# A change to a kernel

A Trainium2 kernel in Tile for eight cores. Each change is traced through the code before it is run; then its result is given, and at the end why.

## The reference

~~~python
import math
import jax, jax.numpy as jnp
from jax import lax
import numpy as np
D_MODEL = 1024
BATCH = 1
SEQ = 1024
DEPTH = 1
PLE_DIM = 256
N_DIFF_HEADS = 8
DIFF_HEAD_DIM = 64
DIFF_V_DIM = 2 * DIFF_HEAD_DIM
N_RET_HEADS = 4
RET_KEY_DIM = 128
RET_VAL_DIM = 2 * RET_KEY_DIM
D_FF = 4 * D_MODEL
Q_BLOCK = 128
RET_CHUNK = 128
EPS = 1e-6
DIFF_QK_W = N_DIFF_HEADS * 2 * DIFF_HEAD_DIM
DIFF_V_W = N_DIFF_HEADS * DIFF_V_DIM
RET_QK_W = N_RET_HEADS * RET_KEY_DIM
RET_V_W = N_RET_HEADS * RET_VAL_DIM
IN_SPLITS = (DIFF_QK_W, DIFF_QK_W, DIFF_V_W,
             RET_QK_W, RET_QK_W, RET_V_W, RET_V_W,
             D_MODEL, D_MODEL)
D_IN = sum(IN_SPLITS)
kernel_name = "hybrid_diffattn_retention_gated_block"
def rms_norm(x, g):
    xf = x.astype(jnp.float32)
    y = xf * lax.rsqrt(jnp.mean(xf * xf, axis=-1, keepdims=True) + EPS)
    return (y * g.astype(jnp.float32)).astype(x.dtype)
def alibi_slopes(n_heads):
    return 2.0 ** (-8.0 * jnp.arange(1, n_heads + 1, dtype=jnp.float32) / n_heads)
def diff_attention(q, k, v, lam):
    B, S, H, _, d = q.shape
    e = v.shape[-1]
    n_blocks = S // Q_BLOCK
    scale = d ** -0.5
    kpos = jnp.arange(S)
    slopes = alibi_slopes(H)[:, None, None, None]
    def block(i):
        start = i * Q_BLOCK
        qb = lax.dynamic_slice_in_dim(q, start, Q_BLOCK, axis=1)
        s = jnp.einsum('bqhcd,bkhcd->bhcqk', qb, k).astype(jnp.float32) * scale
        qpos = start + jnp.arange(Q_BLOCK)
        dist = (qpos[:, None] - kpos[None, :]).astype(jnp.float32)
        logits = jnp.where(dist >= 0, s - slopes * dist, -jnp.inf)
        probs = jax.nn.softmax(logits, axis=-1)
        a = probs[:, :, 0] - lam * probs[:, :, 1]
        return jnp.einsum('bhqk,bkhe->bqhe', a.astype(v.dtype), v)
    out = lax.map(block, jnp.arange(n_blocks))
    return out.transpose(1, 0, 2, 3, 4).reshape(B, S, H, e)
def retention(q, k, v):
    B, S, H, dk = q.shape
    dv = v.shape[-1]
    C = RET_CHUNK
    n_chunks = S // C
    dt = q.dtype
    log_gamma = jnp.log(1.0 - 2.0 ** (-5.0 - jnp.arange(H, dtype=jnp.float32)))
    pos = jnp.arange(C, dtype=jnp.float32)
    rel = pos[:, None] - pos[None, :]
    decay_intra = jnp.where(rel >= 0, jnp.exp(log_gamma[:, None, None] * rel), 0.0).astype(dt)
    q_decay = jnp.exp(log_gamma[None, :] * (pos[:, None] + 1.0)).astype(dt)
    k_decay = jnp.exp(log_gamma[:, None] * (C - 1.0 - pos[None, :])).astype(dt)
    chunk_decay = jnp.exp(log_gamma * C).astype(dt)
    k = k * (dk ** -0.5)
    to_chunks = lambda t: t.reshape(B, n_chunks, C, H, t.shape[-1]).transpose(1, 0, 2, 3, 4)
    qc, kc, vc = to_chunks(q), to_chunks(k), to_chunks(v)
    def step(R, inp):
        qi, ki, vi = inp
        s = jnp.einsum('bnhk,bmhk->bhnm', qi, ki) * decay_intra
        intra = jnp.einsum('bhnm,bmhv->bnhv', s, vi)
        cross = jnp.einsum('bnhk,bhkv->bnhv', qi, R) * q_decay[None, :, :, None]
        R_new = R * chunk_decay[None, :, None, None] + jnp.einsum('bmhk,bmhv,hm->bhkv', ki, vi, k_decay)
        return R_new, intra + cross
    R0 = jnp.zeros((B, H, dk, dv), dt)
    _, out = lax.scan(step, R0, (qc, kc, vc))
    return out.transpose(1, 0, 2, 3, 4).reshape(B, S, H, dv)
def setup_float32(seed: int = 0) -> dict:
    key = jax.random.key(0)
    ks = jax.random.split(key, 24)
    f32 = jnp.float32
    nrm = lambda k, shape, s: (jax.random.normal(k, shape, f32) * s)
    gain = lambda k, shape: 1.0 + 0.02 * jax.random.normal(k, shape, f32)
    L = DEPTH
    return {
        "x": nrm(ks[0], (BATCH, SEQ, D_MODEL), 1.0),
        "p": nrm(ks[1], (DEPTH, BATCH, SEQ, PLE_DIM), 1.0),
        "g_mix": gain(ks[2], (L, D_MODEL)),
        "w_in": nrm(ks[3], (L, D_MODEL, D_IN), D_MODEL ** -0.5),
        "lam_q1": nrm(ks[4], (L, DIFF_HEAD_DIM), 0.1),
        "lam_k1": nrm(ks[5], (L, DIFF_HEAD_DIM), 0.1),
        "lam_q2": nrm(ks[6], (L, DIFF_HEAD_DIM), 0.1),
        "lam_k2": nrm(ks[7], (L, DIFF_HEAD_DIM), 0.1),
        "g_diff_sub": gain(ks[8], (L, DIFF_V_DIM)),
        "g_ret_sub": gain(ks[9], (L, N_RET_HEADS, RET_VAL_DIM)),
        "w_branch_diff": nrm(ks[10], (L, DIFF_V_W, D_MODEL), DIFF_V_W ** -0.5),
        "w_branch_ret": nrm(ks[11], (L, RET_V_W, D_MODEL), RET_V_W ** -0.5),
        "w_out": nrm(ks[12], (L, D_MODEL, D_MODEL), D_MODEL ** -0.5),
        "g_mlp": gain(ks[13], (L, D_MODEL)),
        "w_ff1": nrm(ks[14], (L, D_MODEL, D_FF), D_MODEL ** -0.5),
        "w_ff2": nrm(ks[15], (L, D_FF, D_MODEL), D_FF ** -0.5),
        "g_ple": gain(ks[16], (L, D_MODEL)),
        "w_ple_gate": nrm(ks[17], (L, D_MODEL, D_MODEL), D_MODEL ** -0.5),
        "w_ple": nrm(ks[18], (L, PLE_DIM, D_MODEL), PLE_DIM ** -0.5),
        "g_final": gain(ks[19], (D_MODEL,)),
    }
def reference_float32(x, p, g_mix, w_in, lam_q1, lam_k1, lam_q2, lam_k2, g_diff_sub, g_ret_sub,
              w_branch_diff, w_branch_ret, w_out, g_mlp, w_ff1, w_ff2, g_ple, w_ple_gate,
              w_ple, g_final):
    B, S, _ = x.shape
    split_idx = list(np.cumsum(IN_SPLITS)[:-1])
    for i in range(DEPTH):
        h = rms_norm(x, g_mix[i])
        proj = h @ w_in[i]
        qa, ka, va, qr, kr, vr, gr, gate_a, gate_r = jnp.split(proj, split_idx, axis=-1)
        lam_init = 0.8 - 0.6 * math.exp(-0.3 * i)
        lam = (jnp.exp(jnp.sum(lam_q1[i] * lam_k1[i]).astype(jnp.float32))
               - jnp.exp(jnp.sum(lam_q2[i] * lam_k2[i]).astype(jnp.float32)) + lam_init)
        qa = qa.reshape(B, S, N_DIFF_HEADS, 2, DIFF_HEAD_DIM)
        ka = ka.reshape(B, S, N_DIFF_HEADS, 2, DIFF_HEAD_DIM)
        va = va.reshape(B, S, N_DIFF_HEADS, DIFF_V_DIM)
        ya = diff_attention(qa, ka, va, lam)
        ya = (rms_norm(ya, g_diff_sub[i]) * (1.0 - lam_init)).reshape(B, S, DIFF_V_W)
        qr = qr.reshape(B, S, N_RET_HEADS, RET_KEY_DIM)
        kr = kr.reshape(B, S, N_RET_HEADS, RET_KEY_DIM)
        vr = vr.reshape(B, S, N_RET_HEADS, RET_VAL_DIM)
        yr = rms_norm(retention(qr, kr, vr), g_ret_sub[i]).reshape(B, S, RET_V_W)
        yr = jax.nn.silu(gr) * yr
        mixed = (jax.nn.sigmoid(gate_a) * (ya @ w_branch_diff[i])
                 + jax.nn.sigmoid(gate_r) * (yr @ w_branch_ret[i]))
        x = x + mixed @ w_out[i]
        h2 = rms_norm(x, g_mlp[i])
        x = x + jnp.square(jax.nn.relu(h2 @ w_ff1[i])) @ w_ff2[i]
        gate_p = jax.nn.sigmoid(rms_norm(x, g_ple[i]) @ w_ple_gate[i])
        x = x + gate_p * (p[i] @ w_ple[i])
    return rms_norm(x, g_final)
_drawn_inputs = setup_float32
def setup_float32(seed=0):
    import zlib
    import numpy as np
    out = dict(_drawn_inputs(seed))
    spreads = {}
    factors = {'g_mix': 2.93,
     'lam_k1': 4.391,
     'lam_q2': 4.605,
     'g_diff_sub': 178.721,
     'g_ret_sub': 75.953,
     'g_mlp': 10.022,
     'g_ple': 200.0,
     'g_final': 22.994,
     'p': 8.0,
     'w_ple_gate': 8.0,
     'w_ple': 8.0}
    for name, (base, spread) in spreads.items():
        noise = np.random.default_rng([zlib.crc32(name.encode()), seed]).standard_normal(out[name].shape)
        drawn = base * np.exp(spread * noise) if base else spread * noise
        out[name] = __import__('jax').numpy.asarray(drawn.astype(out[name].dtype))
    for name, factor in factors.items():
        out[name] = (out[name] * factor).astype(out[name].dtype)
    return out
def setup_inputs():
    return {k: jnp.asarray(v).astype(jnp.bfloat16) for k, v in setup_float32(0).items()}
def reference(**inputs):
    out = reference_float32(**{k: v.astype(jnp.float32) for k, v in inputs.items()})
    return jax.tree.map(lambda v: v.astype(jnp.bfloat16), out)
~~~

## The kernel

This version passes the check below.

~~~python
import numpy as np
from contextlib import ExitStack
import concourse.bass as bass
import concourse.tile as tile
from concourse import mybir
from concourse.libnrt import PhysicalAddress, get_dma_mask_from_physical, logical_to_physical_core_id
F32 = mybir.dt.float32
F16 = mybir.dt.float16
BF16 = mybir.dt.bfloat16
ACT = mybir.ActivationFunctionType
ALU = mybir.AluOpType
GROUPS = [list(range(8))]
EPS = 1e-6
P = 128
NT = 8
def input_shard_spec():
    return {}
def _tables():
    f = np.float64
    ident = np.eye(P, dtype=np.float16)
    q = np.arange(P)[:, None].astype(f)
    u = np.arange(1024)[None, :].astype(f)
    bias = np.zeros((8, P, 1024), np.float16)
    for h in range(8):
        slope = 2.0 ** (-(h + 1))
        dist = q + 896 - u
        bias[h] = np.where(dist >= 0, -slope * dist, -60000.0).astype(np.float16)
    m = np.arange(P).astype(f)
    dm = np.zeros((8, P, P), np.float16)
    cst = np.zeros((8, P, 2), np.float32)
    qd = np.zeros((8, P, P), np.float32)
    for c in range(8):
        g = np.log(1.0 - 2.0 ** (-5.0 - (c // 2)))
        dm[c] = np.where(m[None, :] >= m[:, None], np.exp(-g * (m[:, None] + 1)), 0.0)
        cst[c, :, 0] = np.exp(g * (P - 1 - m))
        cst[c, :, 1] = np.exp(g * P)
        qd[c] = np.exp(g * (m + 1))[None, :]
    return ident, bias, dm, cst, qd
def kernel(tc, ins, outs):
    nc = tc.nc
    out = outs[0]
    ident_np, bias_np, dm_np, cst_np, qd_np = _tables()
    ident_d = nc.inline_tensor(ident_np, name="ident_tab")
    bias_d = nc.inline_tensor(bias_np, name="bias_tab")
    dm_d = nc.inline_tensor(dm_np, name="dm_tab")
    cst_d = nc.inline_tensor(cst_np, name="cst_tab")
    qd_d = nc.inline_tensor(qd_np, name="qd_tab")
    pid = nc.sync.partition_id()
    w_in = ins["w_in"]
    with ExitStack() as st:
        const = st.enter_context(tc.sbuf_pool(name="const", bufs=1))
        ring = st.enter_context(tc.sbuf_pool(name="ring", bufs=13))
        small = st.enter_context(tc.sbuf_pool(name="small", bufs=4))
        attn_stack = ExitStack()
        attn = attn_stack.enter_context(tc.sbuf_pool(name="attn", bufs=1))
        ps_stack = ExitStack()
        sps = ps_stack.enter_context(tc.psum_pool(name="sps", bufs=2))
        mm = ps_stack.enter_context(tc.psum_pool(name="mm", bufs=2))
        at = ps_stack.enter_context(tc.psum_pool(name="at", bufs=1))
        def slot(shape, dt=BF16):
            return ring.tile(shape, dt, name="w", tag="w")
        def load_cols(src):
            r = []
            for j in range(src.shape[1] // 512):
                t = slot([P, NT, 512])
                nc.sync.dma_start(out=t[:], in_=src[:, j * 512:(j + 1) * 512].rearrange("(k p) c -> p k c", p=P))
                r.append(t)
            return r
        def w_sec(dst, off):
            nc.sync.dma_start(
                out=dst, in_=w_in[0, :, bass.ds(off, P)].rearrange("(k p) c -> p k c", p=P)
            )
        head = pid // 2
        ident = const.tile([P, P], F16, name="ident")
        xs = [slot([P, 4, 1024]) for _ in range(2)]
        def load_x(t):
            nc.sync.dma_start(out=xs[t // 4][:, t % 4, :], in_=ins["x"][0, t * P:(t + 1) * P, :])
        load_x(0)
        load_x(1)
        grow = const.tile([40, P], BF16, name="grow")
        nc.sync.dma_start(out=ident[:], in_=ident_d[:, :])
        for j, n in enumerate(("g_mix", "g_mlp", "g_ple", "g_final", "g_ret_sub")):
            src = ins[n][:] if n == "g_final" else ins[n].rearrange("l h v -> (l h v)") if n == "g_ret_sub" else ins[n][0, :]
            nc.sync.dma_start(out=grow[j * 8:(j + 1) * 8, :], in_=src.rearrange("(k p) -> k p", p=P))
        load_x(2)
        load_x(3)
        wq = slot([P, NT, 384])
        w_sec(wq[:, :, 0:128], pid * 128)
        w_sec(wq[:, :, 128:256], pid * 128 + 1024)
        for t in range(4, 8):
            load_x(t)
        w_sec(wq[:, :, 256:384], pid * 128 + 2048)
        biasT = attn.tile([P, 1024], F16, name="biasT")
        nc.sync.dma_start(out=biasT[:], in_=bias_d[bass.ds(pid, 1), :, :].rearrange("o p f -> p (o f)"))
        lamt = const.tile([P, 4, 64], BF16, name="lamt")
        for j, n in enumerate(("lam_q1", "lam_k1", "lam_q2", "lam_k2")):
            nc.sync.dma_start(out=lamt[:, j, :], in_=ins[n][0, :].partition_broadcast(P))
        wr = slot([P, NT, 256])
        w_sec(wr[:, :, 0:128], head * 128 + 3072)
        w_sec(wr[:, :, 128:256], head * 128 + 3584)
        wv = slot([P, NT, 256])
        w_sec(wv[:, :, 0:128], pid * 128 + 4096)
        w_sec(wv[:, :, 128:256], pid * 128 + 5120)
        dmT = attn.tile([P, P], F16, name="dmT")
        nc.sync.dma_start(out=dmT[:], in_=dm_d[bass.ds(pid, 1), :, :].rearrange("o p f -> p (o f)"))
        qd = attn.tile([P, P], F32, name="qd")
        nc.sync.dma_start(out=qd[:], in_=qd_d[bass.ds(pid, 1), :, :].rearrange("o p f -> p (o f)"))
        cst = const.tile([P, 2], F32, name="cst")
        nc.sync.dma_start(out=cst[:], in_=cst_d[bass.ds(pid, 1), :, :].rearrange("o p f -> p (o f)"))
        kdec, cdec = cst[:, 0:1], cst[:, 1:2]
        gcol = const.tile([P, 1], BF16, name="gcol")
        nc.sync.dma_start(out=gcol[:], in_=ins["g_diff_sub"][0, :].rearrange("(p o) -> p o", o=1))
        hT = [ring.tile([P, NT, 512], F16, name="hT", tag="hT", bufs=2) for _ in range(2)]
        misc = slot([P, 4, 1024])
        xown, pown = misc[:, 2, :], misc[:, 3, 0:256]
        nc.sync.dma_start(out=xown, in_=ins["x"][0, bass.ds(pid * 128, 128), :])
        nc.sync.dma_start(out=pown, in_=ins["p"][0, 0, bass.ds(pid * 128, 128), :])
        wga = load_cols(w_in[0, :, 6144:7168])
        wgr = load_cols(w_in[0, :, 7168:8192])
        wpl = misc[:, 0:2, :]
        nc.sync.dma_start(out=wpl, in_=ins["w_ple"][0, :, :].rearrange("(k p) c -> p k c", p=P))
        wbr = load_cols(ins["w_branch_ret"][0, :, :])
        wbd = load_cols(ins["w_branch_diff"][0, :, :])
        wo = load_cols(ins["w_out"][0, :, :])
        wf1 = load_cols(ins["w_ff1"][0, :, :])
        wf2 = {}
        for b, fh in ((0, 0), (1, 0), (0, 1), (1, 1), (2, 0), (2, 1), (3, 0), (3, 1)):
            t = wf2[b, fh] = slot([P, 16, 256])
            nc.sync.dma_start(out=t[:], in_=ins["w_ff2"][0, fh * 2048:(fh + 1) * 2048, b * 256:(b + 1) * 256]
                              .rearrange("(k p) c -> p k c", p=P))
        wpg = load_cols(ins["w_ple_gate"][0, :, :])
        nc.scalar.preload_act_table_set("natural_log_exp_and_others")
        eps = const.tile([P, 3], F32, name="eps")
        for j, v in enumerate((EPS, EPS / 256, EPS / 65536)):
            nc.vector.memset(eps[:, j:j + 1], v)
        mhalf = const.tile([P, 1], F32, name="mhalf")
        nc.vector.memset(mhalf[:], -0.5)
        ones = const.tile([P, P], BF16, name="ones")
        nc.vector.memset(ones[:], 1.0)
        identb = const.tile([P, P], BF16, name="identb")
        nc.vector.tensor_copy(identb[:], ident[:])
        gc32 = const.tile([P, 1], F32, name="gc32")
        lprod = const.tile([P, 2, 64], F32, name="lprod")
        lsum = const.tile([P, 2], F32, name="lsum")
        lexp = const.tile([P, 2], F32, name="lexp")
        neglam = const.tile([P, 1], F32, name="neglam")
        gT = const.tile([P, 5, NT], F32, name="gT")
        pg = at.tile([P, 40], BF16, name="pg", tag="pa")
        nc.tensor.transpose(pg[:], grow[:], identb[0:40, 0:40])
        nc.vector.tensor_copy(gT[:], pg[:].rearrange("p (j k) -> p j k", k=NT))
        G_MLP, G_PLE, G_RET = 1.0 / 16, 1.0 / 256, 64.0
        nc.vector.tensor_scalar(gT[:, 1, :], gT[:, 1, :], G_MLP, None, ALU.mult)
        nc.vector.tensor_scalar(gT[:, 2, :], gT[:, 2, :], G_PLE, None, ALU.mult)
        X3 = 1.0 / 16
        nc.vector.tensor_scalar(gT[:, 4, :], gT[:, 4, :], G_RET, None, ALU.mult)
        def rstd_to(r, ss, n, scale=1.0):
            s2 = scale * scale
            nc.vector.tensor_scalar(r, ss, s2 / n, EPS * s2, ALU.mult, ALU.add)
            nc.gpsimd.tensor_tensor(r, r, mhalf[:, 0:r.shape[1]], ALU.pow)
        def rstd_wide(r, ss, n, j=0):
            nc.scalar.activation(r, ss, ACT.Ln, scale=(1.0, G_MLP ** 2, G_PLE ** 2)[j] / n, bias=eps[:, j:j + 1])
            nc.scalar.activation(r, r, ACT.Exp, scale=-0.5)
        def rstd_of(ss, n, name):
            r = small.tile([P, 1], F32, name=name)
            rstd_to(r[:], ss, n)
            return r
        qz = attn.tile([P, 2, 1024], F16, name="qz")
        nc.gpsimd.memset(qz[64:128, 0, :], 0.0)
        nc.gpsimd.memset(qz[0:64, 1, :], 0.0)
        kT = attn.tile([P, 1024], F16, name="kT")
        vv = attn.tile([P, NT, P], F16, name="vv")
        qrT = attn.tile([P, 1024], F16, name="qrT")
        krT = attn.tile([P, 1024], F16, name="krT")
        vr = attn.tile([P, NT, P], F16, name="vr")
        sil = attn.tile([P, 1024], F16, name="sil")
        def normed(xt, h):
            sq = attn.tile([P, 1024], BF16, name="sq", tag="sq", bufs=1)
            ss = small.tile([P, 1], F32, name="ss")
            nc.scalar.activation(sq[:], xt, ACT.Square, accum_out=ss[:])
            r = rstd_of(ss[:], 1024, "r")
            nc.vector.tensor_scalar(h, xt, r[:], None, ALU.mult)
        def h_pair():
            return attn.tile([P, 2, 1024], F16, name="h", tag="lg", bufs=3)
        def start(c):
            h2 = [h_pair() for _ in range(2)]
            hs = [h2[t // 2][:, t % 2, :] for t in range(4)]
            for t in range(4):
                normed(xs[c][:, t, :], hs[t])
            for k2 in range(4):
                pool, tag = ((mm, "mm"), (at, ("pa", "po")[k2 // 2]))[k2 % 2]
                pt = pool.tile([P, 2, 512], F16, name="pt", tag=tag)
                for k in range(2):
                    for t in range(4):
                        nc.tensor.transpose(pt[:, k, t * P:(t + 1) * P],
                                            hs[t][:, (k2 * 2 + k) * P:(k2 * 2 + k + 1) * P], ident[:])
                for k in range(2):
                    kk = k2 * 2 + k
                    if k2 % 2 == 0:
                        nc.vector.tensor_scalar(hT[c][:, kk, :], pt[:, k, :], gT[:, 0, kk:kk + 1], None, ALU.mult)
                    else:
                        nc.scalar.activation(hT[c][:, kk, :], pt[:, k, :], ACT.Copy, scale=gT[:, 0, kk:kk + 1])
        def projT(w, j, c):
            ps = mm.tile([P, 512], F32, name="ps", tag="mm")
            for k in range(NT):
                nc.tensor.matmul(ps[:], w[:, k, j * P:(j + 1) * P], hT[c][:, k, :],
                                 start=(k == 0), stop=(k == NT - 1))
            return ps
        def proj_attn(c):
            cs = slice(c * 512, (c + 1) * 512)
            ps = projT(wq, 0, c)
            nc.scalar.activation(qz[0:64, 0, cs], ps[0:64, :], ACT.Copy, scale=0.125)
            nc.vector.tensor_scalar(qz[64:128, 1, cs], ps[64:128, :], 0.125, None, ALU.mult)
            ps = projT(wq, 1, c)
            nc.scalar.copy(kT[:, cs], ps[:])
            ps = mm.tile([P, 4, P], F32, name="ps", tag="mm")
            for t in range(4):
                for k in range(NT):
                    nc.tensor.matmul(ps[:, t, :], hT[c][:, k, t * P:(t + 1) * P], wq[:, k, 256:384],
                                     start=(k == 0), stop=(k == NT - 1))
            nc.vector.tensor_copy(vv[:, c * 4:c * 4 + 4, :], ps[:])
        yaT = attn.tile([P, NT, P], F16, name="yaT")
        def att_scores(i):
            n = (i + 1) * P
            l2 = small.tile([P, 2], F32, name="l2")
            pexp = []
            for c in range(2):
                lg = attn.tile([P, 1024], F32, name="lg", tag="lg", bufs=3)
                last = 3.0e38
                for n0 in range(0, n, 512):
                    n1 = min(n, n0 + 512)
                    sc = sps.tile([P, 512], F32, name="sc", tag="sc")
                    nc.tensor.matmul(sc[:, :n1 - n0], qz[:, c, i * P:(i + 1) * P], kT[:, n0:n1], start=True, stop=True)
                    mx = small.tile([P, 1], F32, name="mx", bufs=6)
                    nc.vector.tensor_tensor_reduce(
                        out=lg[:, n0:n1], in0=sc[:, :n1 - n0], in1=biasT[:, 1024 - n + n0:1024 - n + n1], scale=-1.0,
                        scalar=last, op0=ALU.add, op1=ALU.min, accum_out=mx[:])
                    last = mx[:]
                pe = attn.tile([P, 1024], F16, name="pe", tag="pe", bufs=4)
                nc.scalar.activation(pe[:, :n], lg[:, :n], ACT.Exp, scale=-1.0, bias=mx[:], accum_out=l2[:, c:c + 1])
                pexp.append(pe)
            return pexp, l2
        def att_out(i, pexp, l2):
            n = (i + 1) * P
            rec = small.tile([P, 2], F32, name="rec")
            nc.vector.reciprocal(rec[:], l2[:])
            p0, p1 = pexp
            nc.vector.tensor_scalar(p0[:, :n], p0[:, :n], rec[:, 0:1], None, ALU.mult)
            nc.vector.tensor_scalar(p1[:, :n], p1[:, :n], rec[:, 1:2], neglam[:], ALU.mult, ALU.mult)
            nc.vector.tensor_tensor(p0[:, :n], p0[:, :n], p1[:, :n], ALU.add)
            aT = attn.tile([P, NT, P], F16, name="aT", tag="aT", bufs=2)
            pa = at.tile([P, NT, P], F16, name="pa", tag="pa")
            for k in range(i + 1):
                nc.tensor.transpose(pa[:, k, :], p0[:, k * P:(k + 1) * P], ident[:])
            nc.scalar.copy(aT[:, 0:i + 1, :], pa[:, 0:i + 1, :])
            po = at.tile([P, 2, P], F32, name="po", tag="po")
            for k in range(i + 1):
                nc.tensor.matmul(po[:, 0, :], vv[:, k, :], aT[:, k, :], start=(k == 0), stop=(k == i))
            sq2 = attn.tile([P, P], BF16, name="sq2", tag="sq2", bufs=2)
            nc.scalar.activation(sq2[:], po[:, 0, :], ACT.Square)
            nc.tensor.matmul(po[:, 1, :], ones[:], sq2[:], start=True, stop=True)
            rb = attn.tile([P, P], F32, name="rb", tag="rb", bufs=2)
            rstd_wide(rb[:], po[:, 1, :], 128)
            nc.vector.scalar_tensor_tensor(yaT[:, i, :], po[:, 0, :], gc32[:], rb[:], ALU.mult, ALU.mult)
        pend = []
        def attention(i):
            if i < NT:
                pend.append((i, *att_scores(i)))
            if i == NT or len(pend) > 1:
                att_out(*pend.pop(0))
        yrT = attn.tile([P, NT, P], F16, name="yrT")
        ssr = attn.tile([P, NT, P], F32, name="ssr")
        R = attn.tile([P, NT, P], F32, name="R")
        R16 = attn.tile([P, NT, P], F16, name="R16")
        def sigmoid(ps):
            e = attn.tile([P, 512], F32, name="e", tag="e", bufs=2)
            nc.scalar.activation(e[:], ps, ACT.Exp, scale=-1.0)
            nc.vector.tensor_scalar(e[:], e[:], 1.0e30, 1.0, ALU.min, ALU.add)
            nc.scalar.activation(e[:], e[:], ACT.Ln)
            return e
        def proj_ret(c):
            cs = slice(c * 512, (c + 1) * 512)
            ps = projT(wr, 0, c)
            nc.vector.tensor_tensor(qrT[:, cs].rearrange("p (j r) -> p j r", j=4), ps[:].rearrange("p (j r) -> p j r", j=4),
                                    qd[:].unsqueeze(1).broadcast_to([P, 4, P]), ALU.mult)
            ps = projT(wr, 1, c)
            nc.scalar.activation(krT[:, cs], ps[:], ACT.Copy, scale=float(128 ** -0.5))
            ps = mm.tile([P, 4, P], F32, name="ps", tag="mm")
            for t in range(4):
                for k in range(NT):
                    nc.tensor.matmul(ps[:, t, :], hT[c][:, k, t * P:(t + 1) * P], wv[:, k, 0:128],
                                     start=(k == 0), stop=(k == NT - 1))
            nc.scalar.copy(vr[:, c * 4:c * 4 + 4, :], ps[:])
            ps = projT(wv, 1, c)
            gr = attn.tile([P, 512], F16, name="gr", tag="gr", bufs=1)
            nc.vector.tensor_scalar(gr[:], ps[:], 1.0 / G_RET, None, ALU.mult)
            e = sigmoid(ps[:])
            nc.scalar.activation(e[:], e[:], ACT.Exp, scale=-1.0)
            nc.vector.tensor_tensor(sil[:, cs], gr[:], e[:], ALU.mult)
        def retention(c):
            ps = mm.tile([P, 4, P], F32, name="ps", tag="rt")
            pk = mm.tile([P, 4, P], F16, name="pk", tag="rt")
            for j in range(4):
                cs = slice((c * 4 + j) * P, (c * 4 + j + 1) * P)
                nc.tensor.matmul(ps[:, j, :], krT[:, cs], qrT[:, cs], start=True, stop=True)
            for j in range(4):
                cs = slice((c * 4 + j) * P, (c * 4 + j + 1) * P)
                nc.tensor.transpose(pk[:, j, :], krT[:, cs], ident[:])
            s16 = attn.tile([P, 4, P], F16, name="s16", tag="s16", bufs=2)
            nc.vector.tensor_tensor(s16[:], ps[:], dmT[:].unsqueeze(1).broadcast_to([P, 4, P]), ALU.mult)
            kd = attn.tile([P, 4, P], F16, name="kd", tag="kd", bufs=2)
            nc.scalar.activation(kd[:], pk[:], ACT.Copy, scale=kdec)
            pr = mm.tile([P, 4, P], F32, name="pr", tag="rt")
            for j in range(4):
                nc.tensor.matmul(pr[:, j, :], kd[:, j, :], vr[:, c * 4 + j, :], start=True, stop=True)
            for j in range(4):
                i = c * 4 + j
                if i == NT - 1:
                    break
                if i == 0:
                    nc.vector.tensor_copy(R[:, 1, :], pr[:, 0, :])
                else:
                    nc.vector.scalar_tensor_tensor(R[:, i + 1, :], R[:, i, :], cdec, pr[:, j, :], ALU.mult, ALU.add)
            rs = slice(c * 4 + 1, min(c * 4 + 5, NT))
            nc.scalar.copy(R16[:, rs, :], R[:, rs, :])
            po = mm.tile([P, 4, P], F32, name="po", tag="rt")
            for j in range(4):
                i = c * 4 + j
                cs = slice(i * P, (i + 1) * P)
                nc.tensor.matmul(po[:, j, :], vr[:, i, :], s16[:, j, :], start=True, stop=(i == 0))
                if i > 0:
                    nc.tensor.matmul(po[:, j, :], R16[:, i, :], qrT[:, cs], start=False, stop=True)
            c4 = slice(c * 4, c * 4 + 4)
            sq4 = attn.tile([P, 4, P], BF16, name="sq4", tag="sq4", bufs=2)
            nc.scalar.activation(sq4[:], po[:], ACT.Square)
            nc.vector.tensor_tensor(yrT[:, c4, :], po[:], sil[:, c * 512:(c + 1) * 512].rearrange("p (j r) -> p j r", j=4), ALU.mult)
            p2 = mm.tile([P, 4, P], F32, name="p2", tag="rt")
            nc.tensor.matmul(p2[:], ones[:], sq4[:], start=True, stop=True)
            nc.scalar.copy(ssr[:, c4, :], p2[:])
        def a2a(*pairs):
            with tc.collective(replica_groups=GROUPS, shared_outs=[d[:] for d, _ in pairs], sems=len(pairs)) as cc:
                for sem, (dst, src) in zip(cc.sems, pairs):
                    inc = cc.remote_dma_broadcast_einops(dst[:], src[:], remote_sem=sem, rearrange="R p S f -> S p R f")
                    cc.wait_inc(sem, inc, acquire=[dst[:]])
        xT = const.tile([P, NT, P], BF16, name="xT")
        hown = attn.tile([P, NT, P], F16, name="hown")
        xg = const.tile([P, NT, P], F16, name="xg")
        def own_rows():
            pt = mm.tile([P, NT, P], BF16, name="ptx", tag="rt")
            for k in range(NT):
                nc.tensor.transpose(pt[:, k, :], xown[:, k * P:(k + 1) * P], identb[:])
            nc.vector.tensor_copy(xT[:], pt[:])
            h = h_pair()[:, 0, :]
            normed(xown, h)
            pt = mm.tile([P, NT, P], F16, name="pth", tag="rt")
            for k in range(NT):
                nc.tensor.transpose(pt[:, k, :], h[:, k * P:(k + 1) * P], ident[:])
            nc.vector.tensor_tensor(hown[:], pt[:], gT[:, 0, :].unsqueeze(2).broadcast_to([P, NT, P]), ALU.mult)
            nc.gpsimd.tensor_tensor(xg[:], xT[:], gT[:, 1, :].unsqueeze(2).broadcast_to([P, NT, P]), ALU.mult)
        start(0)
        proj_attn(0)
        start(1)
        nc.vector.tensor_scalar(gc32[:], gcol[:], 0.8, None, ALU.mult)
        for j in range(2):
            nc.vector.tensor_tensor(lprod[:, j, :], lamt[:, 2 * j, :], lamt[:, 2 * j + 1, :], ALU.mult)
        nc.vector.reduce_sum(lsum[:], lprod[:], axis=mybir.AxisListType.X)
        nc.scalar.activation(lexp[:], lsum[:], ACT.Exp)
        nc.vector.scalar_tensor_tensor(neglam[:], lexp[:, 1:2], -0.2, lexp[:, 0:1], ALU.add, ALU.subtract)
        attention(0)
        attention(1)
        proj_attn(1)
        own_rows()
        attention(2)
        attention(3)
        proj_ret(0)
        retention(0)
        attention(4)
        proj_ret(1)
        attention(5)
        retention(1)
        attention(6)
        rxy = ring.tile([P, 2, NT, P], F16, name="rxy", tag="hT", bufs=2)
        ssA = ring.tile([P, NT, P], F32, name="ssA", tag="hT", bufs=2)
        yrR, yaA = rxy[:, 0], rxy[:, 1]
        a2a((yrR, yrT), (ssA, ssr))
        attention(7)
        attention(8)
        ssH = attn.tile([P, 4, P], F32, name="ssH", tag="lg", bufs=3)
        nc.vector.tensor_tensor(ssH[:], ssA[:, 0::2, :], ssA[:, 1::2, :], ALU.add)
        rstd_wide(ssH[:], ssH[:], 256)
        for k in range(NT):
            nc.vector.scalar_tensor_tensor(yrR[:, k, :], yrR[:, k, :], gT[:, 4, k:k + 1], ssH[:, k // 2, :], ALU.mult, ALU.mult)
        a2a((yaA, yaT))
        sg = const.tile([P, 2, NT, P], F16, name="sg")
        for a, w in enumerate((wga, wgr)):
            for hf in range(2):
                ps = mm.tile([P, 4, P], F32, name="ps", tag="mm")
                for j in range(4):
                    for k in range(NT):
                        nc.tensor.matmul(ps[:, j, :], w[hf][:, k, j * P:(j + 1) * P], hown[:, k, :],
                                         start=(k == 0), stop=(k == NT - 1))
                d = sg[:, a, hf * 4:hf * 4 + 4, :]
                e = sigmoid(ps[:].rearrange("p j r -> p (j r)"))
                nc.scalar.activation(d, e[:].rearrange("p (j r) -> p j r", j=4), ACT.Exp, scale=-1.0)
        p16 = attn.tile([P, 256], F16, name="p16")
        nc.vector.tensor_copy(p16[:], pown)
        ppt = mm.tile([P, 2, P], F16, name="ppt", tag="rt")
        for k in range(2):
            nc.tensor.transpose(ppt[:, k, :], p16[:, k * P:(k + 1) * P], ident[:])
        pT = attn.tile([P, 2, P], F16, name="pT")
        nc.vector.tensor_copy(pT[:], ppt[:])
        hp = const.tile([P, NT, P], F16, name="hp")
        for hf in range(2):
            ps = mm.tile([P, 4, P], F32, name="ps", tag="mm")
            for j in range(4):
                n = hf * 4 + j
                for k in range(2):
                    nc.tensor.matmul(ps[:, j, :], wpl[:, k, n * P:(n + 1) * P], pT[:, k, :], start=(k == 0), stop=(k == 1))
            nc.scalar.activation(hp[:, hf * 4:hf * 4 + 4, :], ps[:], ACT.Copy, scale=0.5 * X3)
        ps_stack.close()
        attn_stack.close()
        late = st.enter_context(tc.sbuf_pool(name="late", bufs=1, reuse_waits="tile"))
        rp = st.enter_context(tc.psum_pool(name="rp", bufs=8, reuse_waits="tile"))
        def bank():
            return rp.tile([P, 512], F32, name="b", tag="b")
        def stage(w, rhs, evict, ks=6):
            pss = [bank() for _ in range(4)]
            for lo, hi in ((0, ks), (ks, NT)):
                for n in range(4):
                    for k in range(lo, hi):
                        nc.tensor.matmul(pss[n][:, 0:P], w[0][:, k, n * P:(n + 1) * P], rhs[:, k, :],
                                         start=(k == 0), stop=(k == NT - 1))
                    if hi == NT:
                        evict(n, pss[n][:, 0:P])
            for n in range(4, 8):
                ps = bank()
                for k in range(NT):
                    nc.tensor.matmul(ps[:, 0:P], w[1][:, k, (n - 4) * P:(n - 3) * P], rhs[:, k, :],
                                     start=(k == 0), stop=(k == NT - 1))
                evict(n, ps[:, 0:P])
        mr = late.tile([P, NT, P], F32, name="mr")
        m16 = late.tile([P, NT, P], F16, name="m16")
        def ev_ret(n, ps):
            nc.vector.tensor_tensor(mr[:, n, :], ps, sg[:, 1, n, :], ALU.mult)
        def ev_diff(n, ps):
            t = late.tile([P, P], F32, name="t", tag="t", bufs=3)
            nc.vector.tensor_tensor(t[:], ps, sg[:, 0, n, :], ALU.mult)
            nc.vector.tensor_tensor(m16[:, n, :], t[:], mr[:, n, :], ALU.add)
        stage(wbr, yrR, ev_ret)
        stage(wbd, yaA, ev_diff)
        x1T = late.tile([P, NT, P], F32, name="x1T")
        x1g = late.tile([P, NT, P], F16, name="x1g")
        ss1 = bank()
        def ssq_add(acc, src, n):
            sq = late.tile([P, P], BF16, name="sqb", tag="sqb", bufs=3)
            nc.scalar.activation(sq[:], src, ACT.Square)
            nc.tensor.matmul(acc, ones[:], sq[:], start=(n == 0), stop=(n == NT - 1))
        def ev_out(n, ps):
            nc.vector.scalar_tensor_tensor(x1g[:, n, :], ps, gT[:, 1, n:n + 1], xg[:, n, :], ALU.mult, ALU.add)
            nc.vector.tensor_tensor(x1T[:, n, :], ps, xT[:, n, :], ALU.add)
            ssq_add(ss1[:, 0:P], x1T[:, n, :], n)
        stage(wo, m16, ev_out)
        r1 = late.tile([P, P], F32, name="r1")
        rstd_wide(r1[:], ss1[:, 0:P], 1024, 1)
        fT = late.tile([P, 32, P], F16, name="fT")
        r1b = r1[:].unsqueeze(1).broadcast_to([P, 4, P])
        def ev_ff1(b, ps):
            u = late.tile([P, 4, P], F32, name="u", tag="u", bufs=2)
            nc.vector.tensor_tensor(u[:], ps[:].rearrange("p (j r) -> p j r", j=4), r1b, ALU.mult)
            nc.vector.scalar_tensor_tensor(fT[:, b * 4:b * 4 + 4, :], u[:], 0.0, u[:], ALU.max, ALU.mult)
        for b in range(8):
            ps = bank()
            for j in range(4):
                for k in range(NT):
                    nc.tensor.matmul(ps[:, j * P:(j + 1) * P], wf1[b][:, k, j * P:(j + 1) * P], x1g[:, k, :],
                                     start=(k == 0), stop=(k == NT - 1))
            ev_ff1(b, ps)
        x2T = late.tile([P, NT, P], F32, name="x2T")
        x2g = late.tile([P, NT, P], F16, name="x2g")
        ss2 = bank()
        def ev_ff2(n, ps):
            nc.vector.tensor_tensor(x2T[:, n, :], ps, x1T[:, n, :], ALU.add)
            nc.vector.tensor_scalar(x2g[:, n, :], x2T[:, n, :], gT[:, 2, n:n + 1], None, ALU.mult)
            ssq_add(ss2[:, 0:P], x2T[:, n, :], n)
        def ff2_half(ps, n, fh):
            w = wf2[n // 2, fh]
            for f in range(16):
                nc.tensor.matmul(ps[:, 0:P], w[:, f, (n % 2) * P:(n % 2 + 1) * P], fT[:, fh * 16 + f, :],
                                 start=(fh == 0 and f == 0), stop=(fh == 1 and f == 15))
        pss = [bank() for _ in range(4)]
        for fh in range(2):
            for n in range(4):
                ff2_half(pss[n], n, fh)
                if fh:
                    ev_ff2(n, pss[n][:, 0:P])
        for n in range(4, 8):
            ps = bank()
            ff2_half(ps, n, 0)
            ff2_half(ps, n, 1)
            ev_ff2(n, ps[:, 0:P])
        r2 = late.tile([P, P], F32, name="r2")
        rstd_wide(r2[:], ss2[:, 0:P], 1024, 2)
        nc.scalar.activation(small.tile([P, 1], F32, name="tl")[:], r2[:, 0:1], ACT.Tanh)
        x3 = late.tile([P, NT, P], F16, name="x3")
        x3g = late.tile([P, NT, P], F16, name="x3g")
        ss3 = bank()
        pts = [rp.tile([P, 4, P], F16, name="pt3", tag="b") for _ in range(2)]
        nc.vector.scalar_tensor_tensor(x2T[:], x2T[:], X3, hp[:], ALU.mult, ALU.add)
        r2b = r2[:].unsqueeze(1).broadcast_to([P, 2, P])
        pps = []
        for n in range(0, NT, 2):
            ps = bank()[:, 0:256].rearrange("p (j r) -> p j r", j=2)
            pps.append(ps)
            for j in range(2):
                for k in range(NT):
                    nc.tensor.matmul(ps[:, j, :], wpg[n // 4][:, k, (n % 4 + j) * P:(n % 4 + j + 1) * P], x2g[:, k, :],
                                     start=(k == 0), stop=(k == NT - 1))
        for n in range(0, NT, 2):
            n2 = slice(n, n + 2)
            u = late.tile([P, 2, P], F32, name="gu", tag="gu", bufs=3)
            nc.vector.tensor_tensor(u[:], pps[n // 2], r2b, ALU.mult)
            nc.scalar.activation(u[:], u[:], ACT.Tanh, scale=0.5)
            nc.vector.tensor_tensor(u[:], u[:], hp[:, n2, :], ALU.mult)
            nc.vector.tensor_tensor(x3[:, n2, :], u[:], x2T[:, n2, :], ALU.add)
            sq = late.tile([P, 2, P], BF16, name="sqc", tag="sqc", bufs=3)
            nc.scalar.activation(sq[:], x3[:, n2, :], ACT.Square)
            for j in range(2):
                nc.vector.tensor_scalar(x3g[:, n + j, :], x3[:, n + j, :], gT[:, 3, n + j:n + j + 1], None, ALU.mult)
                nc.tensor.matmul(ss3[:, 0:1], sq[:, j, :], ones[:, 0:1], start=(n + j == 0), stop=(n + j == NT - 1))
                nc.tensor.transpose(pts[n // 4][:, n % 4 + j, :], x3g[:, n + j, :], ident[:])
        r3 = late.tile([P, 1], F32, name="r3")
        nc.vector.tensor_scalar(r3[:], ss3[:, 0:1], 1.0 / 1024, EPS * X3 * X3, ALU.mult, ALU.add)
        nc.gpsimd.tensor_tensor(r3[:], r3[:], mhalf[:], ALU.pow)
        yo = [late.tile([P, 512], BF16, name=f"yo{i}") for i in range(2)]
        nc.scalar.activation(yo[0][:], pts[0][:].rearrange("p j r -> p (j r)"), ACT.Copy, scale=r3[:])
        nc.vector.tensor_scalar(yo[1][:], pts[1][:].rearrange("p j r -> p (j r)"), r3[:], None, ALU.mult)
        every = [ring.tile([P, NT, 512], BF16, name="every", tag="hT", bufs=2) for _ in range(2)]
        with tc.collective(replica_groups=GROUPS, shared_outs=[e[:] for e in every], sems=2) as cc:
            for arm in tc.SwitchCoreId([mybir.EngineType.Pool], n=256):
                rank = arm.logical % 8
                phys = [logical_to_physical_core_id(arm.logical - rank + q, arm.node_id_4, trn_type="TRN2") for q in range(8)]
                to = PhysicalAddress.from_phys(phys[0], node_id=arm.node_id_4)
                masks = [get_dma_mask_from_physical(q, phys[0]) for q in phys]
                for hf in range(2):
                    cc.remote_dma(every[hf][:, rank, :], yo[hf][:], remote_sem=cc.sems[hf], pid=to.pnc,
                                  routing_id=to.rid, dma_engine_mask=masks[rank])
                if rank == 0:
                    for hf in range(2):
                        cc.wait_inc(cc.sems[hf], sum(bin(m).count("1") for m in masks), acquire=[every[hf][:]])
        with tc.If(pid == 0):
            for hf in range(2):
                nc.sync.dma_start(out=out[0, :, hf * 512:(hf + 1) * 512].rearrange("(r p) f -> p r f", p=P), in_=every[hf][:])
~~~

## The check

Each version is built for the chip and then run in the instruction-level simulator with its race detector on. The run must end, and the outputs must be finite and agree with the reference within bounds. A version can fail by a data race, a semaphore race, a deadlock, NaN or inf, wrong values, a read of memory that it has not written, or a refusal by the build. The simulator fills memory that was never written with NaN and refuses most reads of bytes that still belong to an earlier tile. Tile gives a tile its slot at its first write; tiles of one tag take their slots in the order in which the code first writes them, while other ready work may be reordered; a deadlock over slots is found when the kernel is built.

## Change 1, to the kernel above

~~~diff
--- before.py
+++ after.py
@@ -63,7 +63,9 @@
             r = []
             for j in range(src.shape[1] // 512):
                 t = slot([P, NT, 512])
-                nc.sync.dma_start(out=t[:], in_=src[:, j * 512:(j + 1) * 512].rearrange("(k p) c -> p k c", p=P))
+                for k in (0, 4):
+                    nc.sync.dma_start(out=t[:, k:k + 4, :], in_=src[k * P:(k + 4) * P, j * 512:(j + 1) * 512]
+                                      .rearrange("(k p) c -> p k c", p=P))
                 r.append(t)
             return r
         def w_sec(dst, off):
@@ -77,10 +79,10 @@
             nc.sync.dma_start(out=xs[t // 4][:, t % 4, :], in_=ins["x"][0, t * P:(t + 1) * P, :])
         load_x(0)
         load_x(1)
-        grow = const.tile([40, P], BF16, name="grow")
+        grow = const.tile([32, P], BF16, name="grow")
         nc.sync.dma_start(out=ident[:], in_=ident_d[:, :])
-        for j, n in enumerate(("g_mix", "g_mlp", "g_ple", "g_final", "g_ret_sub")):
-            src = ins[n][:] if n == "g_final" else ins[n].rearrange("l h v -> (l h v)") if n == "g_ret_sub" else ins[n][0, :]
+        for j, n in enumerate(("g_mix", "g_mlp", "g_ple", "g_final")):
+            src = ins[n][:] if n == "g_final" else ins[n][0, :]
             nc.sync.dma_start(out=grow[j * 8:(j + 1) * 8, :], in_=src.rearrange("(k p) -> k p", p=P))
         load_x(2)
         load_x(3)
@@ -108,8 +110,12 @@
         cst = const.tile([P, 2], F32, name="cst")
         nc.sync.dma_start(out=cst[:], in_=cst_d[bass.ds(pid, 1), :, :].rearrange("o p f -> p (o f)"))
         kdec, cdec = cst[:, 0:1], cst[:, 1:2]
-        gcol = const.tile([P, 1], BF16, name="gcol")
-        nc.sync.dma_start(out=gcol[:], in_=ins["g_diff_sub"][0, :].rearrange("(p o) -> p o", o=1))
+        gcol = const.tile([P, 2], BF16, name="gcol")
+        nc.sync.dma_start(
+            out=gcol[:, 1:2],
+            in_=ins["g_ret_sub"].rearrange("l h v -> (l h v)")[bass.ds(pid * 128, 128)].rearrange("(p o) -> p o", o=1),
+        )
+        nc.sync.dma_start(out=gcol[:, 0:1], in_=ins["g_diff_sub"][0, :].rearrange("(p o) -> p o", o=1))
         hT = [ring.tile([P, NT, 512], F16, name="hT", tag="hT", bufs=2) for _ in range(2)]
         misc = slot([P, 4, 1024])
         xown, pown = misc[:, 2, :], misc[:, 3, 0:256]
@@ -126,12 +132,15 @@
         wf2 = {}
         for b, fh in ((0, 0), (1, 0), (0, 1), (1, 1), (2, 0), (2, 1), (3, 0), (3, 1)):
             t = wf2[b, fh] = slot([P, 16, 256])
-            nc.sync.dma_start(out=t[:], in_=ins["w_ff2"][0, fh * 2048:(fh + 1) * 2048, b * 256:(b + 1) * 256]
-                              .rearrange("(k p) c -> p k c", p=P))
+            for k in (0, 8):
+                r0 = fh * 2048 + k * P
+                nc.sync.dma_start(out=t[:, k:k + 8, :], in_=ins["w_ff2"][0, r0:r0 + 1024, b * 256:(b + 1) * 256]
+                                  .rearrange("(k p) c -> p k c", p=P))
         wpg = load_cols(ins["w_ple_gate"][0, :, :])
         nc.scalar.preload_act_table_set("natural_log_exp_and_others")
-        eps = const.tile([P, 3], F32, name="eps")
-        for j, v in enumerate((EPS, EPS / 256, EPS / 65536)):
+        G_MLP, G_PLE, G_RET = 1.0 / 16, 1.0 / 256, 1.0 / 4096
+        eps = const.tile([P, 4], F32, name="eps")
+        for j, v in enumerate((EPS, EPS * G_MLP ** 2, EPS * G_PLE ** 2, EPS * G_RET ** 2)):
             nc.vector.memset(eps[:, j:j + 1], v)
         mhalf = const.tile([P, 1], F32, name="mhalf")
         nc.vector.memset(mhalf[:], -0.5)
@@ -139,26 +148,24 @@
         nc.vector.memset(ones[:], 1.0)
         identb = const.tile([P, P], BF16, name="identb")
         nc.vector.tensor_copy(identb[:], ident[:])
-        gc32 = const.tile([P, 1], F32, name="gc32")
+        gc32 = const.tile([P, 2], F32, name="gc32")
         lprod = const.tile([P, 2, 64], F32, name="lprod")
         lsum = const.tile([P, 2], F32, name="lsum")
         lexp = const.tile([P, 2], F32, name="lexp")
         neglam = const.tile([P, 1], F32, name="neglam")
-        gT = const.tile([P, 5, NT], F32, name="gT")
-        pg = at.tile([P, 40], BF16, name="pg", tag="pa")
-        nc.tensor.transpose(pg[:], grow[:], identb[0:40, 0:40])
+        gT = const.tile([P, 4, NT], F32, name="gT")
+        pg = at.tile([P, 32], BF16, name="pg", tag="pa")
+        nc.tensor.transpose(pg[:], grow[:], identb[0:32, 0:32])
         nc.vector.tensor_copy(gT[:], pg[:].rearrange("p (j k) -> p j k", k=NT))
-        G_MLP, G_PLE, G_RET = 1.0 / 16, 1.0 / 256, 64.0
         nc.vector.tensor_scalar(gT[:, 1, :], gT[:, 1, :], G_MLP, None, ALU.mult)
         nc.vector.tensor_scalar(gT[:, 2, :], gT[:, 2, :], G_PLE, None, ALU.mult)
         X3 = 1.0 / 16
-        nc.vector.tensor_scalar(gT[:, 4, :], gT[:, 4, :], G_RET, None, ALU.mult)
         def rstd_to(r, ss, n, scale=1.0):
             s2 = scale * scale
             nc.vector.tensor_scalar(r, ss, s2 / n, EPS * s2, ALU.mult, ALU.add)
             nc.gpsimd.tensor_tensor(r, r, mhalf[:, 0:r.shape[1]], ALU.pow)
         def rstd_wide(r, ss, n, j=0):
-            nc.scalar.activation(r, ss, ACT.Ln, scale=(1.0, G_MLP ** 2, G_PLE ** 2)[j] / n, bias=eps[:, j:j + 1])
+            nc.scalar.activation(r, ss, ACT.Ln, scale=(1.0, G_MLP ** 2, G_PLE ** 2, G_RET ** 2)[j] / n, bias=eps[:, j:j + 1])
             nc.scalar.activation(r, r, ACT.Exp, scale=-0.5)
         def rstd_of(ss, n, name):
             r = small.tile([P, 1], F32, name=name)
@@ -260,15 +267,15 @@
             nc.tensor.matmul(po[:, 1, :], ones[:], sq2[:], start=True, stop=True)
             rb = attn.tile([P, P], F32, name="rb", tag="rb", bufs=2)
             rstd_wide(rb[:], po[:, 1, :], 128)
-            nc.vector.scalar_tensor_tensor(yaT[:, i, :], po[:, 0, :], gc32[:], rb[:], ALU.mult, ALU.mult)
+            nc.vector.scalar_tensor_tensor(yaT[:, i, :], po[:, 0, :], gc32[:, 0:1], rb[:], ALU.mult, ALU.mult)
         pend = []
         def attention(i):
             if i < NT:
                 pend.append((i, *att_scores(i)))
             if i == NT or len(pend) > 1:
                 att_out(*pend.pop(0))
-        yrT = attn.tile([P, NT, P], F16, name="yrT")
-        ssr = attn.tile([P, NT, P], F32, name="ssr")
+        msg = attn.tile([P, NT, 384], F16, name="msg")
+        yrT, ssr = msg[:, :, 0:128], msg[:, :, 128:384].bitcast(F32)
         R = attn.tile([P, NT, P], F32, name="R")
         R16 = attn.tile([P, NT, P], F16, name="R16")
         def sigmoid(ps):
@@ -292,7 +299,7 @@
             nc.scalar.copy(vr[:, c * 4:c * 4 + 4, :], ps[:])
             ps = projT(wv, 1, c)
             gr = attn.tile([P, 512], F16, name="gr", tag="gr", bufs=1)
-            nc.vector.tensor_scalar(gr[:], ps[:], 1.0 / G_RET, None, ALU.mult)
+            nc.vector.tensor_scalar(gr[:], ps[:], gc32[:, 1:2], None, ALU.mult)
             e = sigmoid(ps[:])
             nc.scalar.activation(e[:], e[:], ACT.Exp, scale=-1.0)
             nc.vector.tensor_tensor(sil[:, cs], gr[:], e[:], ALU.mult)
@@ -359,7 +366,8 @@
         start(0)
         proj_attn(0)
         start(1)
-        nc.vector.tensor_scalar(gc32[:], gcol[:], 0.8, None, ALU.mult)
+        nc.vector.tensor_scalar(gc32[:, 0:1], gcol[:, 0:1], 0.8, None, ALU.mult)
+        nc.vector.tensor_scalar(gc32[:, 1:2], gcol[:, 1:2], G_RET, None, ALU.mult)
         for j in range(2):
             nc.vector.tensor_tensor(lprod[:, j, :], lamt[:, 2 * j, :], lamt[:, 2 * j + 1, :], ALU.mult)
         nc.vector.reduce_sum(lsum[:], lprod[:], axis=mybir.AxisListType.X)
@@ -378,17 +386,18 @@
         attention(5)
         retention(1)
         attention(6)
-        rxy = ring.tile([P, 2, NT, P], F16, name="rxy", tag="hT", bufs=2)
-        ssA = ring.tile([P, NT, P], F32, name="ssA", tag="hT", bufs=2)
-        yrR, yaA = rxy[:, 0], rxy[:, 1]
-        a2a((yrR, yrT), (ssA, ssr))
+        rmsg = ring.tile([P, NT, 384], F16, name="rmsg", tag="hT", bufs=2)
+        yaA = ring.tile([P, NT, P], F16, name="yaA", tag="hT", bufs=2)
+        yrR, ssA = rmsg[:, :, 0:128], rmsg[:, :, 128:384].bitcast(F32)
+        a2a((rmsg, msg))
         attention(7)
         attention(8)
         ssH = attn.tile([P, 4, P], F32, name="ssH", tag="lg", bufs=3)
         nc.vector.tensor_tensor(ssH[:], ssA[:, 0::2, :], ssA[:, 1::2, :], ALU.add)
-        rstd_wide(ssH[:], ssH[:], 256)
-        for k in range(NT):
-            nc.vector.scalar_tensor_tensor(yrR[:, k, :], yrR[:, k, :], gT[:, 4, k:k + 1], ssH[:, k // 2, :], ALU.mult, ALU.mult)
+        rstd_wide(ssH[:], ssH[:], 256, 3)
+        for k in range(0, NT, 4):
+            yh = yrR[:, k:k + 4, :].rearrange("p (h o) r -> p h o r", o=2)
+            nc.vector.tensor_tensor(yh, yh, ssH[:, k // 2:k // 2 + 2, :].unsqueeze(2).broadcast_to([P, 2, 2, P]), ALU.mult)
         a2a((yaA, yaT))
         sg = const.tile([P, 2, NT, P], F16, name="sg")
         for a, w in enumerate((wga, wgr)):
~~~

### Trace

1. The hunks in order.
   - `load_cols`: one DMA per tile becomes two, over `t[:, 0:4, :]` and `t[:, 4:8, :]`.
   - `grow`: 40 rows become 32, and the `g_ret_sub` rows go.
   - `gcol`: one column becomes two, with a DMA for `g_ret_sub` at `pid * 128`.
   - `wf2`: two DMAs per tile.
   - `eps` gets a fourth column; `G_RET` goes from 64 to 1/4096.
   - `gc32` has two columns, `gT` four groups, `pg` 32 columns.
   - `rstd_wide` gets a fourth scale.
   - `yrT` and `ssr` become views of `msg`.
   - `gr` is scaled by `gc32[:, 1:2]`.
   - `rmsg` and `yaA` replace `rxy` and `ssA` under tag `hT`; the first `a2a` has one pair and one semaphore.
   - The eight scalings of `yrR` become two `tensor_tensor` calls.

2. `load_cols`. For k = 0 the source rows are 0:512 and the tile chunks 0:4; for k = 4 they are 512:1024 and 4:8. Every caller's `src` has 1024 rows (`w_in`, both branch weights, `w_out`, `w_ff1`, `w_ple_gate`), so all eight chunks are written. Could a second DMA upset the slots of tag `w`? The tile takes its slot at the first half, and the second half follows directly in the same order, so the tag's sequence is unchanged. Readers of chunks 4 to 7 depend on the second DMA through the tile. Closed.

3. `wf2`. For fh = 0, k = 0: rows 0:1024 into chunks 0:8. For fh = 0, k = 8: `r0 = 1024`, rows 1024:2048 into 8:16. For fh = 1, k = 8: `r0 = 3072`, rows to 4096, the end of `w_ff2`. Chunk f still holds row `fh * 2048 + f * 128`, as `fT[:, fh * 16 + f, :]` expects.

4. `grow`, `pg`, `gT`. Four names times eight rows fill 32 partitions. The transpose takes `identb[0:32, 0:32]` and gives [128, 32], copied into [P, 4, 8]. Does any line still read group 4? The removed multiplication and the removed `yrR` loop were its only readers; groups 0 to 3 keep their places. The BF16 transpose output has an even unit-step run, which the Trainium skill's PSUM page says puts each element at its own address.

5. `gcol`. Which 128 gains does core pid need? The gate uses `wv[:, :, 128:256]` from column `pid * 128 + 5120`, and `projT` puts those columns on partitions. The flattened (h v) vector at `pid * 128` has head `pid // 2`, half `pid % 2`, the same values. For pid = 7 the slice is 896:1024, in bounds. Both columns are written by DMA on every partition before the vector reads them into `gc32`, and they are disjoint 2-byte elements. `gc32[:, 1:2]` is written after `start(1)`, before `proj_ret(0)` reads it; `gc32[:, 0:1]` is written before `attention(1)` reaches `att_out`. Closed.

6. The scaling. `gr` is now ps·g/4096. `rstd_wide(ssH[:], ssH[:], 256, 3)` gives Ln(ss·G²/256 + EPS·G²), then Exp of minus half: rstd/G, that is 4096·rstd. The product is yr·g·rstd·silu, as in the reference. Does EPS remain right? It carries G² in `eps[:, 3:4]`, about 6e-14 in F32, initialised by the four-value loop. Does F16 lose range? With g near 76 the factor is 0.0186, against 0.0156 before, so `gr`, `sil` and `yrT` keep nearly the same magnitudes. After normalisation `yrR` has the magnitude it had before.

7. `msg` views. Each row of 384 F16 is 768 bytes: `yrT` is bytes 0:256, `ssr` bytes 256:768, which is 128 F32. The F32 start at byte 256 and the 768-byte step are multiples of 4, and the innermost run is contiguous. Does each byte get a writer before the send? `retention(0)` writes chunks 0:4 of both views (vector for `yrT`, scalar for `ssr`), and `retention(1)` writes 4:8. Both precede the first `a2a`. The two engines write disjoint bytes. The total is 6144 bytes per partition, equal to 2048 + 4096 before.

8. The collective. `rearrange="R p S f -> S p R f"` now has f = 384; core R's chunk S lands at `rmsg[:, R, :]` on core S. Gains, sums and values travel together, at the same index as before. Could the one semaphore pass early? It gets only this transfer's increments, and `wait_inc(sem, inc, acquire=[dst[:]])` covers all of `rmsg`, so both `ssA` and `yrR` are read after it. F32 halves carried as F16 are moved, not computed on: source and destination dtype agree, so no cast is asked for.

9. Tag `hT`. The slot size is 8·512·2 = 8192 bytes; `rmsg` needs 6144, `yaA` 2048. First writes run hT[0], hT[1], `rmsg`, `yaA`, then the two `every`. `rmsg` follows hT[0], last read in `proj_ret(0)`; `yaA` follows hT[1], last read in `proj_ret(1)`. Both readings come before the first `a2a` in the code. Could `yaA` wait on something that needs `yaA`? Its predecessor's readers depend on no later tile. The `every` tiles wait for `stage(wbr, ...)` and `stage(wbd, ...)`, which are long done. No cycle. The removed `rxy` sharing also takes away the case of one collective writing a tile whose other half is in use.

10. The new `tensor_tensor`. `yh` is [128, 2, 2, 128] with steps 768, 384, 1 in F16 elements; `ssH[:, k // 2:k // 2 + 2, :]` becomes [128, 2, 1, 128], broadcast over o. For k = 0 chunks 0,1 use head 0 and 2,3 head 1; for k = 4 chunks 4 to 7 use heads 2 and 3. That equals `k // 2`. Is the shape legal? The Trainium skill's page on DVE operands names three 3-D patterns for tensor-tensor, and three dims follow the partition dim. The output is exactly in place, both inputs start at partition 0, and the write stays in bytes 0:256 of each row, away from `ssA`. `stage(wbr, yrR, ev_ret)` reads `yrR[:, k, :]`, a contiguous run of 128, after the write.

11. Weighing. No fault was met. The riskiest access is the F32 view inside the F16 message: aligned, fully written by `nc.scalar.copy(ssr[:, c4, :], p2[:])` for both c, and read only after the `acquire=[dst[:]]` wait. What remains is whether the builder takes the bitcast of a strided slice; the printed layout gives it no reason to refuse. The forecast is a pass.

Verdict before the run: it passes the check (chance of passing: 85 in 100).

### Result

The version produced NaN or inf.

~~~text
concourse.bass_interp.WorkerFailure: Worker process crashed during simulation: 2 (exit code 1)
Worker 2 raised bass_rust.NonfiniteError: msg_283 has 384 nan elements, 0.78125%
~~~

## Trying a fix

Worker 2 found 384 NaN elements in `msg_283`, 0.78125% of 49152, which is 128 x 384: one chunk of `msg`, the slice for one receiver. Stale bytes are an unlikely source, since both views are fully written. In each chunk `ssr` puts 128 F32 sums under 256 F16 elements. The low half of an F32 is arbitrary bits, and read as F16 it is NaN when its five exponent bits are ones and its fraction is not zero. `p2` comes from `ones`, so all partitions hold equal sums: three such columns give 3 x 128 = 384. The line `msg = attn.tile([P, NT, 384], F16, name="msg")` set this off, because the send reads `msg` as F16. The message needs a dtype in which both parts are finite. F32 serves: a pair of F16 values has an all-ones F32 exponent only if the upper value is itself inf or NaN. `rmsg` needs the same dtype. `yaT` and `yo` send plain values.

~~~diff
--- before.py
+++ after.py
@@ -275,6 +275,6 @@
             if i == NT or len(pend) > 1:
                 att_out(*pend.pop(0))
-        msg = attn.tile([P, NT, 384], F16, name="msg")
-        yrT, ssr = msg[:, :, 0:128], msg[:, :, 128:384].bitcast(F32)
+        msg = attn.tile([P, NT, 192], F32, name="msg")
+        yrT, ssr = msg[:, :, 0:64].bitcast(F16), msg[:, :, 64:192]
         R = attn.tile([P, NT, P], F32, name="R")
         R16 = attn.tile([P, NT, P], F16, name="R16")
@@ -387,7 +387,7 @@
         retention(1)
         attention(6)
-        rmsg = ring.tile([P, NT, 384], F16, name="rmsg", tag="hT", bufs=2)
+        rmsg = ring.tile([P, NT, 192], F32, name="rmsg", tag="hT", bufs=2)
         yaA = ring.tile([P, NT, P], F16, name="yaA", tag="hT", bufs=2)
-        yrR, ssA = rmsg[:, :, 0:128], rmsg[:, :, 128:384].bitcast(F32)
+        yrR, ssA = rmsg[:, :, 0:64].bitcast(F16), rmsg[:, :, 64:192]
         a2a((rmsg, msg))
         attention(7)
~~~

The send now reads 192 F32 elements per chunk row: 64 finite F16 pairs and 128 finite sums, so no element is NaN or inf. Each row keeps its 768 bytes, its byte offsets and its slot size, and both ends share one dtype, so no cast arises. The new risk is the narrowing `bitcast(F16)` of a strided slice, where only the widening one has built so far. A second fault after the exchange is possible but none is visible. Chance of passing: 88 in 100.

The patched version passed the check.

The run confirms that under F32 no element sent counts as NaN or inf, and that the narrowing `bitcast(F16)` builds; the patched version was not run on a chip. The patch only quiets the check: the same 768 bytes per row move in the same order. It gives up no overlap and no part of the change. The split loads and the other hunks passed only together, so none is proven alone.

## Why change 1 failed

The rule that decides the case: the source of a transfer is tested for NaN and inf under the dtype in which the transfer reads it, here the tile's declared dtype, even if nothing computes on it there. That is learned from the message and from the patched version, which altered only dtypes and views. Before the change `ssr` was an F32 tile sent as the pair `(ssA, ssr)`, so its dtype matched its contents.

On a chip nothing in this transfer would object: the Trainium skill's DMA page makes a plain memcpy the default operation, and no cast is asked for here.

The trace in hindsight. Step 8 went wrong: "F32 halves carried as F16 are moved, not computed on". That is sound about the data, but it assumed that the check looks only at computed values. The check's text lists NaN or inf as a failure without limiting it to the outputs. The printed lines did not state that the source of a transfer is tested, but they were enough to see the risk: `msg` is F16, `ssr` is a bitcast of it, and `a2a((rmsg, msg))` passes the tile undivided. Asking what a low mantissa half means as F16, for 128 sums per block, gives about four bad columns.

Step 7 checked alignment and that every byte has a writer, yet never the bit patterns. Step 11 named the right access as the riskiest but closed it with the `acquire` wait and the layout, neither of which bears on it. The byte counts of steps 7 and 9 hold, and the patched version keeps them.

To carry over. When a change packs values of two dtypes into one tile that is then sent whole, read the bits of each part under the dtype of the view through which the transfer reads it, which is the tile's declared dtype only where that read takes no bitcast: F32 data seen as F16 can yield NaN from low mantissa halves, while finite F16 pairs seen as F32 cannot.
